# Reordering the four quarter-blocks in each seven-product weight piece, with the loads and quarter sums that read them

A Trainium2 kernel in Tile, reviewed for correctness before it was run.

## The reference

~~~python
import math
import jax, jax.numpy as jnp
from jax import lax
import numpy as np
D_MODEL = 2048
BATCH = 1
SEQ = 256
DEPTH = 1
HEAD_DIM = 128
A_Q_HEADS = 8
A_KV_HEADS = 2
A_GROUP = A_Q_HEADS // A_KV_HEADS
A_HALF_WINDOW = 128
A_BLOCK = 128
B_PATTERNS = ((128, 1), (512, 4), (2048, 16))
B_N_GROUPS = len(B_PATTERNS)
B_HEADS_PER_GROUP = 4
B_HEADS = B_N_GROUPS * B_HEADS_PER_GROUP
B_BLOCK = 64
N_BUCKETS = 32
MAX_DISTANCE = 1024
N_BIAS_HEADS = A_Q_HEADS + B_HEADS
A_Q_W = A_Q_HEADS * HEAD_DIM
A_KV_W = A_KV_HEADS * HEAD_DIM
B_W = B_HEADS * HEAD_DIM
B_OUT_W = B_HEADS_PER_GROUP * HEAD_DIM
IN_PROJ_W = A_Q_W + 2 * A_KV_W + 3 * B_W + 2 * D_MODEL
D_FF = 11 * D_MODEL // 4
CONV_WIDTH = 3
PLE_DIM = 256
RMS_EPS = 1e-6
NEG_INF = -1e30
kernel_name = "hybrid_gated_window_dilated_encoder"
def rms_norm(x, g):
    xf = x.astype(jnp.float32)
    y = xf * lax.rsqrt(jnp.mean(xf * xf, axis=-1, keepdims=True) + RMS_EPS)
    return (y * g.astype(jnp.float32)).astype(x.dtype)
def t5_bucket(rel):
    half = N_BUCKETS // 2
    max_exact = half // 2
    n = jnp.abs(rel)
    side = jnp.where(rel > 0, half, 0)
    nf = jnp.maximum(n, 1).astype(jnp.float32)
    large = max_exact + (jnp.log(nf / max_exact) / math.log(MAX_DISTANCE / max_exact)
                         * (half - max_exact)).astype(jnp.int32)
    large = jnp.minimum(large, half - 1)
    return side + jnp.where(n < max_exact, n, large)
def band_bias(table, half_w, blk, dilation):
    rel = (jnp.arange(blk + 2 * half_w)[None, :] - half_w) - jnp.arange(blk)[:, None]
    b = table[t5_bucket(rel * dilation)]
    return jnp.transpose(b, (2, 0, 1))
def banded_attention(q, k, v, bias, half_w, blk, sink=None):
    n, hkv, g, L, hd = q.shape
    nb = -(-L // blk)
    lp = nb * blk
    kw = blk + 2 * half_w
    q = jnp.pad(q, ((0, 0), (0, 0), (0, 0), (0, lp - L), (0, 0)))
    pad_kv = ((0, 0), (0, 0), (half_w, lp - L + half_w), (0, 0))
    k = jnp.pad(k, pad_kv)
    v = jnp.pad(v, pad_kv)
    kidx = jnp.arange(nb)[:, None] * blk + jnp.arange(kw)[None, :]
    kb = jnp.take(k, kidx, axis=2)
    vb = jnp.take(v, kidx, axis=2)
    qb = q.reshape(n, hkv, g, nb, blk, hd)
    s = jnp.einsum('nhgbqd,nhbkd->nhgbqk', qb, kb).astype(jnp.float32) * (hd ** -0.5)
    s = s + bias[None, :, :, None].astype(jnp.float32)
    kpos = (kidx - half_w)[:, None, :]
    qpos = (jnp.arange(nb)[:, None] * blk + jnp.arange(blk)[None, :])[:, :, None]
    valid = (jnp.abs(kpos - qpos) <= half_w) & (kpos >= 0) & (kpos < L)
    s = jnp.where(valid, s, NEG_INF)
    m = jnp.max(s, axis=-1)
    if sink is not None:
        sk = sink.astype(jnp.float32)[None, :, :, None, None]
        m = jnp.maximum(m, sk)
    pexp = jnp.exp(s - m[..., None])
    denom = jnp.sum(pexp, axis=-1)
    if sink is not None:
        denom = denom + jnp.exp(sk - m)
    out = jnp.einsum('nhgbqk,nhbkd->nhgbqd', pexp.astype(v.dtype), vb).astype(jnp.float32)
    out = (out / denom[..., None]).astype(v.dtype)
    lse = m + jnp.log(denom)
    out = out.reshape(n, hkv, g, lp, hd)[:, :, :, :L]
    lse = lse.reshape(n, hkv, g, lp)[:, :, :, :L]
    return out, lse
def windowed_gqa(q, k, v, table, sink):
    b, s, _ = q.shape
    q = q.reshape(b, s, A_KV_HEADS, A_GROUP, HEAD_DIM).transpose(0, 2, 3, 1, 4)
    k = k.reshape(b, s, A_KV_HEADS, HEAD_DIM).transpose(0, 2, 1, 3)
    v = v.reshape(b, s, A_KV_HEADS, HEAD_DIM).transpose(0, 2, 1, 3)
    bias = band_bias(table[:, :A_Q_HEADS], A_HALF_WINDOW, A_BLOCK, 1).reshape(
        A_KV_HEADS, A_GROUP, A_BLOCK, A_BLOCK + 2 * A_HALF_WINDOW)
    out, _ = banded_attention(q, k, v, bias, A_HALF_WINDOW, A_BLOCK,
                              sink.reshape(A_KV_HEADS, A_GROUP))
    return out.transpose(0, 3, 1, 2, 4).reshape(b, s, A_Q_W)
def to_residue(t, dil):
    b, s, h, hd = t.shape
    return t.reshape(b, s // dil, dil, h, hd).transpose(0, 2, 3, 1, 4).reshape(b * dil, h, s // dil, hd)
def dilated_attention(q, k, v, table):
    b, s, _ = q.shape
    hg = B_HEADS_PER_GROUP
    qg = q.reshape(b, s, B_N_GROUPS, hg, HEAD_DIM)
    kg = k.reshape(b, s, B_N_GROUPS, hg, HEAD_DIM)
    vg = v.reshape(b, s, B_N_GROUPS, hg, HEAD_DIM)
    outs = []
    lses = []
    for gi, (window, dil) in enumerate(B_PATTERNS):
        half = window // (2 * dil)
        L = s // dil
        h0 = A_Q_HEADS + gi * hg
        bias = band_bias(table[:, h0:h0 + hg], half, B_BLOCK, dil)[:, None]
        o, lse = banded_attention(to_residue(qg[:, :, gi], dil)[:, :, None],
                                  to_residue(kg[:, :, gi], dil),
                                  to_residue(vg[:, :, gi], dil), bias, half, B_BLOCK)
        outs.append(o[:, :, 0].reshape(b, dil, hg, L, HEAD_DIM).transpose(0, 3, 1, 2, 4).reshape(b, s, hg, HEAD_DIM))
        lses.append(lse[:, :, 0].reshape(b, dil, hg, L).transpose(0, 3, 1, 2).reshape(b, s, hg))
    alpha = jax.nn.softmax(jnp.stack(lses, axis=0), axis=0)
    y = jnp.sum(alpha[..., None] * jnp.stack(outs, axis=0).astype(jnp.float32), axis=0)
    return y.astype(q.dtype).reshape(b, s, B_OUT_W)
def dwconv_centred(t, w, bias):
    pad = CONV_WIDTH // 2
    s = t.shape[1]
    tp = jnp.pad(t, ((0, 0), (pad, pad), (0, 0)))
    acc = tp[:, 0:s] * w[0]
    for j in range(1, CONV_WIDTH):
        acc = acc + tp[:, j:j + s] * w[j]
    return acc + bias
def setup_inputs(seed: int = 0) -> dict:
    key = jax.random.key(seed)
    ks = jax.random.split(key, 20)
    f32 = jnp.float32
    def nrm(k, shape, scale):
        return jax.random.normal(k, shape, f32) * scale
    def gain(k, shape):
        return 1.0 + 0.05 * jax.random.normal(k, shape, f32)
    return {
        "x": nrm(ks[0], (BATCH, SEQ, D_MODEL), 1.0),
        "p": nrm(ks[1], (DEPTH, BATCH, SEQ, PLE_DIM), 1.0),
        "rel_bias_table": nrm(ks[2], (N_BUCKETS, N_BIAS_HEADS), 0.5),
        "attn_norm": gain(ks[3], (DEPTH, D_MODEL)),
        "w_in": nrm(ks[4], (DEPTH, D_MODEL, IN_PROJ_W), D_MODEL ** -0.5),
        "sink_a": nrm(ks[5], (DEPTH, A_Q_HEADS), 0.5),
        "w_branch_a": nrm(ks[6], (DEPTH, A_Q_W, D_MODEL), A_Q_W ** -0.5),
        "w_branch_b": nrm(ks[7], (DEPTH, B_OUT_W, D_MODEL), B_OUT_W ** -0.5),
        "w_out": nrm(ks[8], (DEPTH, D_MODEL, D_MODEL), D_MODEL ** -0.5),
        "ffn_norm": gain(ks[9], (DEPTH, D_MODEL)),
        "w_ffn_gate": nrm(ks[10], (DEPTH, D_MODEL, D_FF), D_MODEL ** -0.5),
        "w_ffn_up": nrm(ks[11], (DEPTH, D_MODEL, D_FF), D_MODEL ** -0.5),
        "conv_w": nrm(ks[12], (DEPTH, CONV_WIDTH, D_FF), CONV_WIDTH ** -0.5),
        "conv_b": nrm(ks[13], (DEPTH, D_FF), 0.02),
        "w_ffn_down": nrm(ks[14], (DEPTH, D_FF, D_MODEL), D_FF ** -0.5),
        "ple_norm": gain(ks[15], (DEPTH, D_MODEL)),
        "w_ple_gate": nrm(ks[16], (DEPTH, D_MODEL, D_MODEL), D_MODEL ** -0.5),
        "w_ple_proj": nrm(ks[17], (DEPTH, PLE_DIM, D_MODEL), PLE_DIM ** -0.5),
        "final_norm": gain(ks[18], (D_MODEL,)),
    }
def reference(x, p, rel_bias_table, attn_norm, w_in, sink_a, w_branch_a, w_branch_b, w_out,
              ffn_norm, w_ffn_gate, w_ffn_up, conv_w, conv_b, w_ffn_down,
              ple_norm, w_ple_gate, w_ple_proj, final_norm):
    split_points = np.cumsum([A_Q_W, A_KV_W, A_KV_W, B_W, B_W, B_W, D_MODEL]).tolist()
    for i in range(DEPTH):
        h = rms_norm(x, attn_norm[i])
        proj = h @ w_in[i]
        qa, ka, va, qb, kb, vb, ga, gb = jnp.split(proj, split_points, axis=-1)
        ya = windowed_gqa(qa, ka, va, rel_bias_table, sink_a[i])
        yb = dilated_attention(qb, kb, vb, rel_bias_table)
        merged = jax.nn.sigmoid(ga) * (ya @ w_branch_a[i]) + jax.nn.sigmoid(gb) * (yb @ w_branch_b[i])
        x = x + merged @ w_out[i]
        hf = rms_norm(x, ffn_norm[i])
        g = dwconv_centred(hf @ w_ffn_gate[i], conv_w[i], conv_b[i])
        x = x + (jax.nn.gelu(g) * (hf @ w_ffn_up[i])) @ w_ffn_down[i]
        gate_p = jax.nn.sigmoid(rms_norm(x, ple_norm[i]) @ w_ple_gate[i])
        x = x + gate_p * (p[i] @ w_ple_proj[i])
    return rms_norm(x, final_norm)
_drawn_inputs = setup_inputs
def setup_inputs(seed=0):
    import zlib
    import numpy as np
    out = dict(_drawn_inputs(seed))
    spreads = {}
    factors = {'attn_norm': 6.223, 'sink_a': 8.0, 'conv_b': 25.226, 'ple_norm': 54.928, 'ffn_norm': 6.725}
    for name, (base, spread) in spreads.items():
        noise = np.random.default_rng([zlib.crc32(name.encode()), seed]).standard_normal(out[name].shape)
        drawn = base * np.exp(spread * noise) if base else spread * noise
        out[name] = __import__('jax').numpy.asarray(drawn.astype(out[name].dtype))
    for name, factor in factors.items():
        out[name] = (out[name] * factor).astype(out[name].dtype)
    return out
~~~

## The kernel before

This version passed the check below.

Parts that the change does not touch are left out, as marked.

~~~python
import math
from contextlib import ExitStack
import numpy as np
import concourse.bass as bass
import concourse.tile as tile
from concourse import mybir
from concourse._compat import with_exitstack
F32 = mybir.dt.float32
FR = mybir.dt.float32r
AF = mybir.ActivationFunctionType
ALU = mybir.AluOpType
AX = mybir.AxisListType
P = 128
T = 256
D = 2048
KC = D // P
HD = 128
QH, KVH = 8, 2
GRP = QH // KVH
HALF_A = 128
PATTERNS = ((128, 1), (512, 4), (2048, 16))
NG, HG = 3, 4
BH = NG * HG
NH = QH + BH
NBUCK = 32
MAXD = 1024
FF = 11 * D // 4
FC = FF // P
FHALF = FC // 2
EPS = 1e-6
NEG = -1e30
SCALE = HD ** -0.5
PIECE = 16
SUB = 8
QUARTERS = KC // 4
W4 = 4 * P
AW = 3 * P
BW = T + 1
HALVES = [slice(t * P, (t + 1) * P) for t in range(2)]
QA, KA, VA = 0, 8, 10
QB, KB, VB = 12, 24, 36
GA, GB = 48, 64
def _bucket(rel):
    half = NBUCK // 2
    exact = half // 2
    n = np.abs(rel)
    side = np.where(rel > 0, half, 0)
    nf = np.maximum(n, 1).astype(np.float64)
    large = exact + (np.log(nf / exact) / math.log(MAXD / exact) * (half - exact)).astype(np.int64)
    return side + np.where(n < exact, n, np.minimum(large, half - 1))
def _plan():
    def project(kind, i, n):
        jobs.append((kind, i, "w_in", n, 0, KC))
    jobs = []
    for g in range(KVH):
        project("k", g, KA + g)
    for h in range(FIRST - KVH):
        project("q", h, QA + h)
    jobs.append(("v", (0, 1), "w_in", (VA, VA + 1), 0, KC))
    for h in range(FIRST - KVH, QH):
        project("q", h, QA + h)
    def values(heads):
        jobs.append(("v", tuple(KVH + h for h in heads), "w_in", tuple(VB + h for h in heads), 0, KC))
    def keys(j, groups):
        for g in groups:
            project("k", KVH + g * HG + j, KB + g * HG + j)
    for j in range(HG):
        keys(j, [0] if j == 1 else range(NG))
        for g in range(NG):
            project("q", QH + g * HG + j, QB + g * HG + j)
        if j == 0:
            keys(1, range(1, NG))
            far = [g * HG + e for g in range(1, NG) for e in range(HG)]
            jobs.append(("v8", tuple(KVH + h for h in far), "w_in", tuple(VB + h for h in far), 0, KC))
            values(range(HG))
    def wide(kind, name, k0, count, first=0, quarters=range(QUARTERS)):
        for c in quarters:
            n = first + 4 * c
            jobs.append((kind, c + 2 * (kind == "pg"), name, tuple(range(n, n + 4)), k0, count))
    for quarters in ([0], [1], [2, 3]):
        for c in quarters:
            both = tuple(first + 4 * c + e for first in (GA, GB) for e in range(4))
            if not c:
                wide("ba", "w_branch_a", 0, QH, 0, [c])
            jobs.append(("gab", c, "w_in", both, 0, KC))
        for c in quarters:
            if c:
                wide("ba", "w_branch_a", 0, QH, 0, [c])
            wide("bb", "w_branch_b", 0, HG, 0, [c])
    for c in range(2):
        jobs.append(("o", c, "w_out", tuple(range(8 * c, 8 * c + 8)), 0, KC))
    jobs.append(("gg", 0, "w_ffn_gate", tuple(range(TOGETHER)), 0, KC))
    for half in range(2):
        for f in range(FHALF + 1):
            if f + half * FHALF < TOGETHER:
                pass
            elif f < FHALF:
                jobs.append(("g", half * FHALF + f, "w_ffn_gate", half * FHALF + f, 0, KC))
            if f:
                jobs.append(("u", half * FHALF + f - 1, "w_ffn_up", half * FHALF + f - 1, 0, KC))
        for c in range(2):
            jobs.append(("d%d" % half, c, "w_ffn_down", tuple(range(8 * c, 8 * c + 8)), half * FHALF, FHALF))
    wide("pp", "w_ple_proj", 0, 2)
    jobs.append(("pgs", 0, "w_ple_gate", tuple(range(8)), 0, KC))
    wide("pg", "w_ple_gate", 0, KC, 8, range(2))
    return jobs
TOGETHER = 3
AHEAD = 8 + 5 + 4 * 4
SAVED = 8
SPLIT = 4
ROWS = 7
SHL = 6
LATER = 4
WHOLE = (2, 3, 6, 7)
GATED = (1, 2, 3, 5)
FARS = (1, 2, 3, 5, 6)
MADE_AT = [(9, 1), (10, 8), (11, 14), (13, 4), (14, 12), (16, 14), (18, 2),
           (19, 4), (19, 9), (19, 14), (20, 8), (21, 3), (23, 8), (25, 8), (27, 12), (30, 0), (31, 14),
           (34, 0), (37, 0), (38, 4), (38, 11), (39, 2), (40, 6), (40, 12), (41, 3), (43, 4), (43, 11), (44, 5), (46, 0)]
def _pairs(kind, c):
    if kind == "pgs":
        return [0, 1, 4, 5, 2, 6, 7, 3], range(4, 8)
    if kind == "v8":
        return [0, 1, 2, 4, 3, 5, 6, 7], FARS
    if kind == "gab":
        return [0, 4, 1, 2, 6, 3, 5, 7], GATED
    if kind == "o":
        return ([2, 4, 5, 6, 7, 0, 1, 3] if c else [0, 1, 2, 4, 5, 6, 7, 3]), range(LATER, LATER + 4)
    if kind == "d1" and c == 1:
        return [5, 0, 1, 6, 2, 3, 7, 4, 8, 9, 10], range(5)
    return [8, 0, 1, 2, 3, 9, 4, 5, 6, 7, 10], range(SAVED)
FIRST = 7
START = FIRST + 1
_JOBS = _plan()
WARM = 9
_FAR = next(i for i, j in enumerate(_JOBS) if j[0] == "v8")
_PGS = next(i for i, j in enumerate(_JOBS) if j[0] == "pgs")
_HALF = next(i for i, j in enumerate(_JOBS) if j[0] == "g" and j[1] == FHALF)
def _stream():
    blocks = [(j[2], j[4] + k, j[3]) for k in range(KC) for j in _JOBS[:FIRST]]
    for kind, half, name, n, k0, count in _JOBS[FIRST:]:
        if isinstance(n, tuple) and len(n) == 8:
            order, seven = _pairs(kind, half)
            _EIGHT.update(range(len(blocks), len(blocks) + KC * len(order), PIECE))
            for m in order:
                if m in seven:
                    _SEVEN.append(len(blocks))
                each = [(2 * m + 1, n[4:] + n[:4]), (2 * m, n)] if m in seven else [(2 * m, n), (2 * m + 1, n)]
                blocks += [(name, k0 + k, c) for k, cs in each for c in cs]
            _ENDS[kind] = len(_SEVEN) - 1
            continue
        if kind == "gg":
            blocks += [(name, k, c) for h in range(0, KC, SUB) for c in n for k in range(h, h + SUB)]
            continue
        blocks += [(name, k, c) for k in range(k0, k0 + count) for c in (n if isinstance(n, tuple) else (n,))]
    return blocks
_SEVEN, _EIGHT, _ENDS = [], set(), {}
_BLOCKS = _stream()
_NPIECES = len(_BLOCKS) // PIECE
assert _NPIECES * PIECE == len(_BLOCKS)
def _whole(a):
    if _BLOCKS[a][0] == "w_in":
        return False
    return _BLOCKS[a][0] in ("w_out", "w_ple_gate") or (_BLOCKS[a + SUB][1] % FHALF) // 2 in WHOLE
def _splits():
    subs = [(int(a), n, None) for a, n in zip(np.cumsum([0, 1, 2, 5, 4]), (1, 2, 5, 4, 4))]
    for a in range(PIECE, len(_BLOCKS), PIECE):
        if a in _SEVEN:
            subs += [(a, PIECE, part) for part in range(4)]
        else:
            subs += [(a + o, SUB, None) for o in range(0, PIECE, SUB)]
    return subs
_SUBS = _splits()
_LAST = list(_ENDS.values())
_SUB_OF = {a + o: (i, o) for i, (a, n, part) in enumerate(_SUBS) if not part for o in range(n)}
@with_exitstack
def _encoder(ctx: ExitStack, tc, xt, pt, cols, table, onehot, mask, ident_in, last_gain, wts, xrows, out):
    nc = tc.nc
    const = ctx.enter_context(tc.tile_pool(name="const", bufs=1))
    wpool = ctx.enter_context(tc.tile_pool(name="wpool", bufs=1))
    big = ctx.enter_context(tc.tile_pool(name="big", bufs=2))
    dram = ctx.enter_context(tc.tile_pool(name="dram", bufs=1, space=bass.MemoryType.DRAM))
    ps = ctx.enter_context(tc.tile_pool(name="ps", bufs=1, space=bass.MemoryType.PSUM))
    x = const.tile([P, KC, T], F32, name="x")
    cl = const.tile([P, 4 * KC + 4 * FC + QH], F32, name="cl")
    nc.scalar.dma_start(cl[:, :KC], cols[:, :KC])
    nc.scalar.dma_start(x[:, 0:1, :], xt[:, 0:1, :])
    ident = const.tile([P, P], F32, name="ident")
    ones = const.tile([P, P], F32, name="ones")
    nc.vector.memset(ones, 1.0)
    mhalf = const.tile([P, 4], F32, name="mhalf")
    nc.vector.memset(mhalf, -0.5)
    warm = const.tile([P, 4], F32, name="warm")
    nc.scalar.activation(warm, mhalf, AF.Tanh)
    idle = ps.tile([P, P], F32, name="misc")
    for _ in range(WARM):
        nc.tensor.matmul(idle, ones, ones, start=True, stop=True)
    def gain(i, n):
        return cl[:, i * KC + n:i * KC + n + 1]
    def tap(i, f):
        return cl[:, 4 * KC + i * FC + f:4 * KC + i * FC + f + 1]
    sinks = cl[:, 4 * KC + 4 * FC:]
    keep = tc.keep_in_program_order
    raws, subs = {}, {}
    pairs_of, kept = {}, {}
    state = {"raw": 0, "sub": 0, "at": 0, "back": 0}
    held = {}
    def load(r, a=0, b=PIECE):
        src = wts[r].rearrange("p (b n) -> p b n", n=P)
        for h in range(a // SUB, -(-b // SUB)):
            c, d = max(a - h * SUB, 0), min(b - h * SUB, SUB)
            if c == 0:
                raws[2 * r + h] = wpool.tile([P, SUB, P], F32, name="raw", bufs=6)
            nc.sync.dma_start(raws[2 * r + h][:, c:d, :], src[:, h * SUB + c:h * SUB + d, :])
            state["raw"] = 2 * r + h + 1
    def load_all(i):
        while state["raw"] < min(i, 2 * _NPIECES):
            r, h = divmod(state["raw"], 2)
            seven = h and r * PIECE in _SEVEN
            load(r, h * SUB, h * SUB + (4 if seven else SUB))
            if seven and _whole(r * PIECE):
                nc.sync.dma_start(raws[2 * r + h][:, 4:, :], kept[_SEVEN.index(r * PIECE)][1])
    def split_to(i):
        while state["sub"] < min(i, len(_SUBS)):
            s = state["sub"]
            a, n, part = _SUBS[s]
            h, o = divmod(a, SUB)
            load_all(h + 6 + (part == 3))
            if part is None:
                src = raws[h][:, o:min(o + n, SUB), :]
            else:
                src = (raws[h + 1][:, :4, :], pairs_of.get(a), raws[h], raws[h + 1])[part]
            hi = wpool.tile(list(src.shape), FR, name="whi", bufs=4)
            lo = wpool.tile(list(src.shape), FR, name="wlo", bufs=4)
            nc.scalar.activation(hi, src, AF.Copy)
            ins = nc.vector.tensor_tensor(lo, src, hi.bitcast(F32), op=ALU.subtract)
            if a // PIECE * PIECE in _EIGHT:
                keep(ins)
            subs[s] = (hi, lo)
            state["sub"] = s + 1
            if part is not None:
                t2, t4 = raws[h + 1][:, 4:, :], raws[h + 1][:, :4, :]
            if part == 0 and not _whole(a):
                keep(nc.vector.tensor_tensor(t2, raws[h][:, :4, :], pairs_of[a][:, :4, :], op=ALU.add))
            if part == 1:
                keep(nc.vector.tensor_tensor(t4, raws[h][:, 4:, :], t2, op=ALU.add))
                j = _SEVEN.index(a)
                if all(not j <= e < j + (3 if j > _ENDS["gab"] else 2) for e in _LAST):
                    back()
    def quarters(j):
        src = wts[_SEVEN[j] // PIECE].rearrange("p (b n) -> p b n", n=P)
        two, one = two_sums(), row().rearrange("p (b n) -> p b n", n=P)
        held["quarters", j] = two, one
        keep(nc.gpsimd.dma_start(two, src[:, SUB:, :]))
        keep(nc.gpsimd.dma_start(one, src[:, :4, :]))
    def sums_of_quarters(j):
        two, one = held.pop(("quarters", j))
        b11, b12 = two[:, :4, :], two[:, 4:, :]
        todo = [(b11, b12, b11), (b12, one, b12), (one, one, b11)]
        tiles = [two, one]
        if not _whole(_SEVEN[j]):
            todo.pop()
            tiles.pop()
        for dst, p, q in todo:
            keep(nc.vector.tensor_tensor(dst, p, q, op=ALU.add))
        kept[j] = []
        for t in tiles:
            kept[j].append(dram.tile([P, t.shape[1], P], F32, name="kept%d" % j))
            keep(nc.gpsimd.dma_start(kept[j][-1], t))
    def sums_in_memory(j):
        c = T + 4 + len(kept)
        keep(nc.scalar.activation(edges[:, c:c + 1], mhalf[:, :1], AF.Copy))
        keep(nc.gpsimd.tensor_tensor(edges[:, c + 32:c + 33], edges[:, c:c + 1], mhalf[:, :1], op=ALU.mult))
        src = wts[_SEVEN[j] // PIECE].rearrange("p (b n) -> p b n", n=P)
        b22, b12 = src[:, :4, :], src[:, SUB + 4:, :]
        two = dram.tile([P, SUB, P], F32, name="kept%d" % j)
        kept[j] = [two]
        keep(nc.gpsimd.dma_start(two, src[:, SUB:, :]))
        if _whole(_SEVEN[j]):
            kept[j].append(dram.tile([P, 4, P], F32, name="kept%d" % j))
            keep(nc.gpsimd.dma_start(kept[j][1], b22))
        keep(nc.gpsimd.dma_start(two[:, :4, :], b12, accum_op=ALU.add))
        keep(nc.gpsimd.dma_start(two[:, 4:, :], b22, accum_op=ALU.add))
        if _whole(_SEVEN[j]):
            keep(nc.gpsimd.dma_start(kept[j][1], two[:, :4, :], accum_op=ALU.add))
    def early_row():
        return ap_.tile([P, W4], F32, name="row", tag="qf", bufs=4)
    def two_sums():
        return held["ff"].tile([P, SUB, P], F32, name="sums", bufs=3)
    def back():
        j = state["back"]
        t = two_sums() if "ff" in held else ap_.tile([P, SUB, P], F32, name="sums", tag="near", bufs=2)
        pairs_of[_SEVEN[j]] = t
        nc.sync.dma_start(t, kept[j][0])
        state["back"] = j + 1
    def firsts_to(end):
        while state["at"] < end:
            a = state["at"]
            s, o = _SUB_OF[a]
            b = min(end, _SUBS[s][0] + _SUBS[s][1])
            turned = s > 6 and s % 2 == 1
            parts = [(low, c) for low in (turned, not turned) for c in range(a, b)]
            if b == FIRST * KC:
                parts.sort(key=lambda p: p[1])
            for low, c in parts:
                k, e = divmod(c, FIRST)
                w, m = subs[s][low][:, o + c - a, :], hs[:, k, :]
                nc.tensor.matmul(firsts[e][:, T * low:], w, m[:, :2 * T - T * low], start=(k == 0 and not low),
                                 stop=(k == KC - 1 and low != turned), skip_group_check=True)
            state["at"] = b
            if b == _SUBS[s][0] + _SUBS[s][1]:
                del subs[s]
    def product(i, moving, n):
        acc = ps.tile([P, 2 * T], F32, name="acc", bufs=3)
        for g in range(n // SUB):
            eight(acc, lambda k: run_due(i, SUB * g + k), lambda k: moving(SUB * g + k), g == 0, g == n // SUB - 1)
        return acc
    def eight(acc, due_at, moving, first, last):
        s, _ = _SUB_OF[state["at"]]
        for p in range(2 * SUB):
            if p % 2 == 0:
                due_at(p // 2)
                split_to(s + 3)
            hi, lo = subs[s]
            k = p % SUB
            m = moving(k)
            if (p < SUB) == first:
                nc.tensor.matmul(acc, hi[:, k, :], m, start=(first and k == 0), stop=(last and k == SUB - 1),
                                 skip_group_check=True)
            else:
                nc.tensor.matmul(acc[:, T:], lo[:, k, :], m[:, :T], start=False, stop=False, skip_group_check=True)
        state["at"] += SUB
        del subs[s]
    def products_by_halves(i, moving):
        accs = []
        for g in range(2 * TOGETHER):
            h, e = divmod(g, TOGETHER)
            if h == 0:
                tag = "sp" if e < 2 else "acc"
                accs.append(ps.tile([P, 2 * T], F32, name="acc", tag=tag, bufs=2 if e < 2 else 3))
            eight(accs[e], lambda k: run_due(i, SUB * g + k), lambda k: moving(SUB * h + k), h == 0, h == 1)
        return accs
    def wide_product(i, still, n, w, tag, places=HALVES, late=0):
        accs = [ps.tile([P, W4], F32, name="acc", tag=tag, bufs=3 if tag == "acc" else 2) for _ in places]
        def step(k, t, hi, lo):
            xh, xl = (still(k)[:, c:c + T][:, places[t]] for c in (0, T))
            acc = accs[t][:, :w * P]
            nc.tensor.matmul(acc, xh, hi, start=(k == 0), stop=False)
            nc.tensor.matmul(acc, xh, lo, start=False, stop=False)
            nc.tensor.matmul(acc, xl, hi, start=False, stop=(k == n - 1 - t * late))
        later = []
        for k in range(n):
            run_due(i, k)
            b = state["at"]
            s, o = _SUB_OF[b]
            split_to(s + 3)
            hi, lo = (m[:, o:o + w, :] for m in subs[s])
            step(k, 0, hi, lo)
            if k < n - late:
                step(k, 1, hi, lo)
            else:
                later.append((k, 1, hi, lo))
            state["at"] = b + w
            if o == _SUBS[s][1] - w:
                del subs[s]
        def rest(side=None):
            acc, c = (accs[1][:, :T], 0) if side is None else (side, T // P)
            for e, (k, t, hi, lo) in enumerate(later):
                xh, xl = (still(k)[:, c:c + T][:, places[t]] for c in (0, T))
                for i, (xs, ws) in enumerate(((xh, hi), (xh, lo), (xl, hi))):
                    nc.tensor.matmul(acc, xs, ws[:, c:c + T // P, :], start=(side is not None and e + i == 0),
                                     stop=(e + i == len(later) + 1), skip_group_check=True)
        return accs, rest
    def seven_product(i, order, seven, still, sums, tags, done):
        bank = {}
        def of(name):
            if name not in bank:
                tag = tags[name]
                bank[name] = ps.tile([P, W4], F32, name="acc", tag=tag, bufs={"acc": 3, "misc": 1}.get(tag, 2))
            return bank[name]
        seen, uses = {}, {}
        for m in order:
            for name in ("p2", "p3", "p4") + (("p1", "p5", "p6", "p7") if m in seven else ("p2", "p3", "p4", "c22", "c22")):
                uses[name] = uses.get(name, 0) + 1
        def step(name, pair, hi, lo):
            xh, xl = pair
            seen[name] = e = seen.get(name, 0) + 1
            acc = of(name)
            nc.tensor.matmul(acc, xh, hi, start=(e == 1), stop=False)
            nc.tensor.matmul(acc, xh, lo, start=False, stop=False)
            nc.tensor.matmul(acc, xl, hi, start=False, stop=(e == uses[name]))
# ... lines 392 to 394 left out
        for m in order:
            b = state["at"]
            s, _ = _SUB_OF[b]
            if m in seven:
                each = ([("p1", a(2 * m, 0), 0, 0)],
                        [("p5", sums(m, 0), 1, 0), ("p7", sums(m, 2), 1, 4)],
                        [("p3", sums(m, 3), 2, 0), ("p2", a(2 * m + 1, 0), 2, 4)],
                        [("p4", a(2 * m + 1, 1), 3, 0), ("p6", sums(m, 1), 3, 4)])
            else:
                each = [[(name, a(2 * m + e, t), e, o) for name, t, o in (("p2", 0, 0), ("p3", 0, 4), ("p4", 1, 0),
                                                                         ("c22", 1, 4))] for e in range(2)]
            for e, steps in enumerate(each):
                if m not in seven or e % 2 == 0:
                    run_due(i, k)
                    k += 1
# ... lines 410 to 413 left out
                del subs[s + part]
            state["at"] = b + PIECE
            if m == [e for e in order if e in seven][-1]:
                done(bank)
        return bank
    sc = ctx.enter_context(tc.tile_pool(name="sc", bufs=2))
    def gather(acc, scale=1.0, u=None, keep=lambda ins: ins):
        t = sc.tile([P, T], F32, name="t")
        keep(nc.scalar.activation(t, acc[:, T:], AF.Copy, scale=scale))
        if u is None:
            u = sc.tile([P, T], F32, name="u")
# ... lines 425 to 428 left out
        return u
    def halves(dst, src):
        hi, lo = dst[:, :T], dst[:, T:]
        if len(src.shape) == 3:
            hi, lo = (a.rearrange("p (i e) -> p i e", e=2) for a in (hi, lo))
        nc.scalar.activation(hi, src, AF.Copy)
        nc.vector.tensor_tensor(lo, src, hi.bitcast(F32), op=ALU.subtract)
    def gained(dst, src, g):
        nc.scalar.activation(dst[:, :T], src, AF.Copy, scale=g)
        nc.vector.scalar_tensor_tensor(dst[:, T:], src, g, dst[:, :T].bitcast(F32),
                                       op0=ALU.mult, op1=ALU.subtract)
    def sums(total, columns):
        s = ps.tile([P, len(columns)], F32, name="misc")
# ... lines 442 to 444 left out
    def rowsums(parts):
        s = sc.tile([P, 2], F32, name="sum")
        keep(nc.vector.tensor_reduce(s, parts, axis=AX.X, op=ALU.add))
        return s
    def root(s, n):
        v = sc.tile([P, n], F32, name="rv", bufs=2)
        nc.vector.tensor_scalar(v, s, 1.0 / D, EPS, op0=ALU.mult, op1=ALU.add)
        r = sc.tile([P, n], F32, name="rr", bufs=3)
        nc.gpsimd.tensor_tensor(r, v, mhalf[:, :n], op=ALU.pow)
        return r
    def norm(s, n):
        r = root(s, n)
        dg = sc.tile([P, T], F32, name="rdg", bufs=1)
# ... lines 458 to 460 left out
    def spread(dg):
        b = ps.tile([P, T], F32, name="misc")
        nc.tensor.matmul(b, ones, dg, start=True, stop=True)
        return b
    def rms(i, total, key, n):
        def ask():
            rc[key], dg = norm(total(), n)
            def tell():
                b = spread(dg)
                rt[key] = sc.tile([P, T], F32, name="rms")
# ... lines 471 to 481 left out
    ap_ = att.enter_context(tc.tile_pool(name="att", bufs=2))
    yab = ap_.tile([P, (QH + HG) * 2 * T + P], FR, name="yab", bufs=1)
    yab = yab[:, 40:40 + (QH + HG) * 2 * T].rearrange("p (k t) -> p k t", t=2 * T)
    hs = big.tile([P, KC, 2 * T], FR, name="mov", bufs=1)
    edges = sc.tile([P, 2 * T + 4], F32, name="edges", bufs=1)
    edged, tot = [edges[:, e:e + T + 2] for e in (0, T + 2)], edges[:, :T]
    hb0 = big.tile([P, GRP, AW], F32, name="hb0", tag="b0", bufs=1)
    shared = big.tile([P, KC - SPLIT, 2 * T], FR, name="merged", tag="b1", bufs=1)
# ... lines 490 to 494 left out
    oh = ap_.tile([NBUCK, 2 * T], F32, name="oh", tag="near", bufs=2)
    tb = sc.tile([NBUCK, NH], F32, name="tb", bufs=1)
    mk = ap_.tile([NH, 2 * T], F32, name="mk", tag="s1", bufs=2)
    order = [(0, 1), (0, 0, 1), (0, 1, 3), (0, 3, SUB), (1, 2), (0, SUB, 12), (0, 12, PIECE), (2, 3)]
    chunk = 3
    for r in range(1, FIRST):
        need = -(-((r + 1) * PIECE) // FIRST)
        mid = (chunk + need + 1) // 2
        order += [(chunk, mid), (r, 0, SUB), (mid, need), (r, SUB, PIECE)]
        chunk = need
    for step in order:
        if len(step) == 3:
            load(*step)
        elif step[0]:
            nc.sync.dma_start(x[:, step[0]:step[1], :], xt[:, step[0]:step[1], :])
    nc.sync.dma_start(cl[:, KC:], cols[:, KC:])
    nc.sync.dma_start(ident, ident_in)
    nc.sync.dma_start(oh, onehot)
    nc.sync.dma_start(tb, table)
    nc.sync.dma_start(mk, mask)
    ohr = ap_.tile([NBUCK, 2 * T], FR, name="ohr", tag="near", bufs=2)
    tbs = sc.tile([NBUCK, 2, NH], FR, name="tbs", tag="u", bufs=2)
    squares = ap_.tile([P, 4, T], F32, name="squares", tag="s3", bufs=1)
    def square(c):
        q = ap_.tile([P, 4, T], F32, name="sq4", tag=("v", "vf")[c % 2], bufs=1) if c else squares
# ... lines 520 to 522 left out
    firsts = [ps.tile([P, 2 * T], F32, name="first", tag=tag, bufs=3 if tag == "acc" else 2)
# ... lines 524 to 544 left out
    b = ps.tile([NH, 2 * T], F32, name="misc")
    for e in range(2):
        nc.tensor.matmul(b, tbs[:, e], ohr, start=(e == 0), stop=(e == 1))
    rows = ap_.tile([NH, 2 * T], F32, name="rows", tag="s1", bufs=2)
    keep(nc.vector.tensor_tensor(rows, b, mk, op=ALU.add))
    hold = dram.tile([NH, 2 * T], F32, name="hold")
    nc.sync.dma_start(hold, rows)
    def bias(h0, n):
        if h0 < QH:
# ... lines 554 to 556 left out
        else:
            dst, lines, skip = hbc[:, h0 - QH - HG:h0 - QH - HG + n, :], [[2, P]], 1
        nc.sync.dma_start(dst, bass.AP(tensor=hold.tensor, offset=hold.offset + h0 * 2 * T + skip,
                                       ap=lines + [[2 * T, n], [1, dst.shape[-1]]]))
    def view(a, offset, *dims):
# ... lines 562 to 570 left out
    def scores(heads, y):
        n = len(heads)
        wide = T if n == 1 else 2 * T
        s = ap_.tile([P, 2, wide], F32, name="s", tag="s%d" % n, bufs=2 if n == 1 else 1)
        if n > 1:
            sp = ps.tile([P, 2, T], F32, name="sp", bufs=2)
# ... lines 577 to 584 left out
        sp = ps.tile([P, 2, T], F32, name="sp", bufs=2)
# ... lines 586 to 591 left out
        mx = ap_.tile([P, 2], F32, name="mx")
        nc.vector.tensor_reduce(mx, s, axis=AX.X, op=ALU.max)
        nm = ap_.tile([P, 2], F32, name="nm")
# ... lines 595 to 599 left out
        den = ap_.tile([P, 2], F32, name="den")
        for t in range(2):
            nc.scalar.activation(s[:, t, :], s[:, t, :], AF.Exp, bias=nm[:, t:t + 1], accum_out=den[:, t:t + 1])
        if n == 1:
            es = ap_.tile([P, 2], F32, name="es")
            nc.scalar.activation(es, nm, AF.Exp, bias=sk)
            nc.vector.tensor_tensor(den, den, es, op=ALU.add)
        rd = ap_.tile([P, 2], F32, name="rd")
# ... lines 608 to 611 left out
    def turn(s):
        n = s.shape[-1] // P
        near = ap_.tile([P, 2, 2, T], FR, name="near", bufs=2)
        far = ap_.tile([P, 2, T], F32, name="far", bufs=1) if n > 2 else None
        for c in range(0, n, 2):
            p = ps.tile([P, 2, T], F32, name="pt", bufs=2)
# ... lines 618 to 626 left out
    def values(w, heads, y):
        near, far = w
        o = ps.tile([P, T], F32, name="misc")
# ... lines 630 to 658 left out
    def after(job, i, acc, u=None):
        ff = held.get("ff")
        kind, n = job[0], job[1]
        if kind in ("q", "k", "v"):
            if kind == "v":
# ... lines 664 to 666 left out
                if near:
                    v = ap_.tile([P, 2, 2, w], FR, name="v", bufs=1)
                else:
                    v = ap_.tile([P, 2, w], F32, name="vf", bufs=1)
# ... lines 671 to 684 left out
            if near:
                r = ap_.tile([P, 2 * T], FR, name=kind + "f", bufs=4 if kind == "q" else 2)
# ... lines 687 to 693 left out
            else:
                r = ap_.tile([P, T], F32, name=kind, bufs=2 if kind == "q" else 5)
# ... lines 696 to 705 left out
        elif kind == "g":
            u, e = gather(acc), edged[n % 2]
            mid, c = view(e, 1 + P, (-P, 2), (1, P)), ff.tile([P, T], F32, name="c", bufs=3)
# ... lines 709 to 716 left out
        elif kind == "u":
# ... lines 718 to 720 left out
            if f < 2 * SAVED:
                if f % 2 == 0:
                    held["two"] = ff.tile([P, 2, T], F32, name="two", tag="row", bufs=ROWS)
# ... lines 724 to 743 left out
    def sums_of_input(m, first=False):
        spare = None
        if first:
            both = ap_.tile([P, 2, W4], F32, name="vf", bufs=1)
# ... lines 748 to 774 left out
    def row():
        return held["ff"].tile([P, W4], F32, name="row", bufs=ROWS)
    def quarter(n, t, c):
        return res[:, t, (2 * n + c) * W4:(2 * n + c + 1) * W4]
    def to_residual(n, t, c, a):
        keep(nc.gpsimd.dma_start(quarter(n, t, c), a, accum_op=ALU.add))
    def spread_sums(n, bank, end):
        u = row()
# ... lines 783 to 800 left out
    def layered(pr):
        held["ps"] = held["ff"].tile([P, 2, 2 * T], FR, name="pw", tag="sums", bufs=3)
# ... lines 803 to 812 left out
    def features():
        held["hf"] = big.tile([P, KC, 2 * T], FR, name="mov", bufs=1)
    def flip(n, dst, norm):
        p = ps.tile([P, 2, T], F32, name="pt", bufs=2)
# ... lines 817 to 843 left out
    def merge(n, e, m):
        late = n == QUARTERS - 1
        p = ps.tile([P, 2, T], F32, name="pt", tag="acc" if late else "pt", bufs=3 if late else 2)
# ... lines 847 to 880 left out
    def last_gates(n, acc, rest):
# ... lines 882 to 884 left out
        other = ps.tile([P, T], F32, name="acc", tag="acc", bufs=3)
# ... lines 886 to 900 left out
    def so_far():
        e = held["so"] = sc.tile([P, 2], F32, name="sum")
        nc.vector.tensor_reduce(e, held["ss3"][:, :, :QUARTERS - 1], axis=AX.X, op=ALU.add)
        nc.vector.tensor_scalar(e, e, D * EPS, None, op0=ALU.add)
    def last_root(t):
        r = sc.tile([P, 1], F32, name="rr", bufs=3)
        v = sc.tile([P, 1], F32, name="rv", bufs=2)
        nc.vector.tensor_tensor(v, held["ss3"][:, t, QUARTERS - 1:], held["so"][:, t:t + 1], op=ALU.add)
        nc.gpsimd.tensor_tensor(r, v, mhalf[:, :1], op=ALU.pow)
        return r
    def finish(t, r, tail):
        whole = res[:, t, :]
        a, b = 768, D - W4
        if t:
            ends = (a, a + T, b)
            for c, d in zip(ends, ends[1:]):
                keep(nc.vector.tensor_scalar(whole[:, c:d], whole[:, c:d], r, None, op0=ALU.mult))
                nc.sync.dma_start(rows_of[t][:, c:d], whole[:, c:d])
            keep(nc.scalar.activation(whole[:, :a], whole[:, :a], AF.Copy, scale=r))
            nc.scalar.dma_start(rows_of[t][:, :a], whole[:, :a])
            keep(nc.vector.tensor_scalar(tail, tail, r, None, op0=ALU.mult))
            nc.sync.dma_start(rows_of[t][:, b:], tail)
            return
        keep(nc.vector.tensor_scalar(tail, tail, r, None, op0=ALU.mult))
        nc.sync.dma_start(rows_of[t][:, b:], tail)
        keep(nc.scalar.activation(whole[:, :a], whole[:, :a], AF.Copy, scale=r))
        nc.sync.dma_start(rows_of[t][:, :a], whole[:, :a])
        keep(nc.scalar.activation(whole[:, a:b], whole[:, a:b], AF.Copy, scale=r))
        nc.sync.dma_start(rows_of[t][:, a:b], whole[:, a:b])
    rows_of = [bass.AP(tensor=out.tensor, offset=out.offset + t * D, ap=[[2 * D, P], [1, D]]) for t in range(2)]
    res = x.rearrange("p k t -> p (k t)").rearrange("p (t n) -> p t n", t=2)
# ... lines 932 to 943 left out
    for i, job in enumerate(_JOBS):
        kind, n, _, _, _, blocks = job
        if kind == "gab" and n == 0:
            held["rc"] = sc.tile([P, 2], F32, name="sum")
            nc.vector.tensor_scalar(held["rc"], rc[0][:, :2], 0.5, None, op0=ALU.mult)
        if kind == "gab" and n == 1:
            held["merged"] = [big.tile([P, SPLIT, 2 * T], FR, name="merged", tag="b0", bufs=1), shared]
        if kind == "o" and n == 0:
            att.close()
            ff = held["ff"] = ctx.enter_context(tc.tile_pool(name="ff", bufs=1))
            marks = ff.tile([P, 5, 2, QUARTERS], F32, name="marks")
# ... lines 955 to 959 left out
        if kind == "gg":
            nc.vector.memset(view(edges, 0, (T + 2, 2), (T + 1, 2)), 0.0)
            held["shl"] = [big.tile([P, 2, 4, k, P], FR, name="shl", tag=a, bufs=1)
# ... lines 963 to 971 left out
        if i == _FAR - 6:
            held["first"] = big.tile([P, SPLIT, 2 * T], FR, name="first", tag="b0", bufs=1)
# ... lines 974 to 992 left out
        if kind == "ba" and n == QUARTERS - 1:
            held["early"] = big.tile([P, 2, 4, QUARTERS, P], FR, name="early", tag="mov", bufs=1)
# ... lines 995 to 997 left out
        if kind == "gg" or (kind == "g" and n == FHALF):
            held["act"] = ff.tile([P, FHALF, 2 * T], FR, name="act")
        if kind == "d1" and n == 0:
            held["pl"] = big.tile([P, KC, 2 * T], FR, name="mov", bufs=1)
            pr = [ff.tile([P, T], F32, name="pr", tag="c", bufs=3) for _ in range(2)]
# ... lines 1003 to 1019 left out
        if kind == "pp" and n == 0:
            end = ff.tile([P, 4 * QUARTERS, W4], F32, name="end", tag="act")
# ... lines 1022 to 1024 left out
            held["late"] = big.tile([P, 2, 4, 4, P], FR, name="late", tag="b1", bufs=1)
# ... lines 1026 to 1035 left out
        if i < FIRST:
            firsts[i] = gather(firsts[i], SCALE if kind == "q" else 1.0,
                               ap_.tile([P, T], F32, name="first", tag="k" if i < 5 else "q", bufs=5 if i < 5 else 2),
# ... lines 1039 to 1048 left out
        elif kind in ("o", "d0", "d1", "gab", "pgs", "v8"):
# ... lines 1050 to 1059 left out
            if kind == "gab":
                if n == 0:
                    pass
                elif n < QUARTERS - 1:
                    th = ap_.tile([P, 2, 2, W4], F32, name="th", tag="v", bufs=1)
                    held["th", n] = {"ga": [th[:, 0, t] for t in range(2)], "gb": [th[:, 1, t] for t in range(2)]}
                else:
                    th = ap_.tile([P, 2, W4], F32, name="th", tag="s3", bufs=1)
                    held["th", n] = {"ga": [th[:, t] for t in range(2)],
                                     "gb": [ap_.tile([P, W4], F32, name="th", tag="s1", bufs=2) for t in range(2)]}
            th = held.get(("th", "pp" if kind == "pgs" else n))
            def first_gate(bank):
                t4 = ap_.tile([P, 2, 2, W4], F32, name="th", tag="v", bufs=1)
# ... lines 1073 to 1094 left out
        elif kind in ("ba", "bb"):
            if kind == "ba":
                held["m"] = ap_.tile([P, 2, W4], F32, name="m", tag="vf", bufs=1)
# ... lines 1098 to 1138 left out
def _layout(inputs):
    f = np.float32
    w = {n: np.asarray(inputs[n])[0] for n in ("w_in", "w_branch_a", "w_branch_b", "w_out", "w_ffn_gate",
                                                "w_ffn_up", "w_ffn_down", "w_ple_gate", "w_ple_proj")}
    wts = np.empty((_NPIECES, P, PIECE, P), f)
    for i, (name, k, n) in enumerate(_BLOCKS):
        wts[i // PIECE, :, i % PIECE, :] = w[name][k * P:(k + 1) * P, n * P:(n + 1) * P]
    feats = lambda a: np.asarray(a).reshape(-1, P).T
    twins = np.arange(T).reshape(P, 2).T.reshape(T)
# ... lines 1148 to 1162 left out
    return {
        "xt": xt, "pt": pt, "cols": cols,
        "table": np.asarray(inputs["rel_bias_table"]), "onehot": onehot, "mask": mask, "ident": np.eye(P, dtype=f),
        "last_gain": np.broadcast_to(np.asarray(inputs["final_norm"]), (P, D)), "wts": wts.reshape(_NPIECES, P, PIECE * P),
        "xrows": x.reshape(2, P, D),
    }
def kernel(**inputs):
# ... lines 1170 to 1173 left out
    for name, a in _layout(inputs).items():
        a = np.ascontiguousarray(a)
        arrays[f"in_{name}"] = a
        args.append(nc.dram_tensor(f"in_{name}", a.shape, mybir.dt.from_np(a.dtype), kind="ExternalInput").ap())
    args.append(nc.dram_tensor("out_0", (2, P, D), F32, kind="ExternalOutput").ap())
# ... lines 1179 to 1184 left out
~~~

## The change

Each sixteen-block weight piece for a seven-product pair is now stored in DRAM as B11, B12, B22, B21 instead of B22, B21, B11, B12. B11, B12, B22 then lie next to each other, so the sums B11+B12 and B12+B22 made in memory need one accumulating DMA over eight blocks instead of two over four. The loader swaps the two halves of such a piece, so the SBUF tiles keep the content and order that the split and matmul code expects.

~~~diff
--- before.py
+++ after.py
@@ -144,9 +144,9 @@
             _EIGHT.update(range(len(blocks), len(blocks) + KC * len(order), PIECE))
             for m in order:
                 if m in seven:
                     _SEVEN.append(len(blocks))
-                each = [(2 * m + 1, n[4:] + n[:4]), (2 * m, n)] if m in seven else [(2 * m, n), (2 * m + 1, n)]
+                each = [(2 * m, n), (2 * m + 1, n[4:] + n[:4] if m in seven else n)]
                 blocks += [(name, k0 + k, c) for k, cs in each for c in cs]
             _ENDS[kind] = len(_SEVEN) - 1
             continue
         if kind == "gg":
@@ -210,9 +210,10 @@
         for h in range(a // SUB, -(-b // SUB)):
             c, d = max(a - h * SUB, 0), min(b - h * SUB, SUB)
             if c == 0:
                 raws[2 * r + h] = wpool.tile([P, SUB, P], F32, name="raw", bufs=6)
-            nc.sync.dma_start(raws[2 * r + h][:, c:d, :], src[:, h * SUB + c:h * SUB + d, :])
+            o = SUB * (1 - h if r * PIECE in _SEVEN else h)
+            nc.sync.dma_start(raws[2 * r + h][:, c:d, :], src[:, o + c:o + d, :])
             state["raw"] = 2 * r + h + 1
     def load_all(i):
         while state["raw"] < min(i, 2 * _NPIECES):
             r, h = divmod(state["raw"], 2)
@@ -250,10 +251,10 @@
     def quarters(j):
         src = wts[_SEVEN[j] // PIECE].rearrange("p (b n) -> p b n", n=P)
         two, one = two_sums(), row().rearrange("p (b n) -> p b n", n=P)
         held["quarters", j] = two, one
-        keep(nc.gpsimd.dma_start(two, src[:, SUB:, :]))
-        keep(nc.gpsimd.dma_start(one, src[:, :4, :]))
+        keep(nc.gpsimd.dma_start(two, src[:, :SUB, :]))
+        keep(nc.gpsimd.dma_start(one, src[:, SUB:SUB + 4, :]))
     def sums_of_quarters(j):
         two, one = held.pop(("quarters", j))
         b11, b12 = two[:, :4, :], two[:, 4:, :]
         todo = [(b11, b12, b11), (b12, one, b12), (one, one, b11)]
@@ -271,17 +272,15 @@
         c = T + 4 + len(kept)
         keep(nc.scalar.activation(edges[:, c:c + 1], mhalf[:, :1], AF.Copy))
         keep(nc.gpsimd.tensor_tensor(edges[:, c + 32:c + 33], edges[:, c:c + 1], mhalf[:, :1], op=ALU.mult))
         src = wts[_SEVEN[j] // PIECE].rearrange("p (b n) -> p b n", n=P)
-        b22, b12 = src[:, :4, :], src[:, SUB + 4:, :]
         two = dram.tile([P, SUB, P], F32, name="kept%d" % j)
         kept[j] = [two]
-        keep(nc.gpsimd.dma_start(two, src[:, SUB:, :]))
+        keep(nc.gpsimd.dma_start(two, src[:, :SUB, :]))
         if _whole(_SEVEN[j]):
             kept[j].append(dram.tile([P, 4, P], F32, name="kept%d" % j))
-            keep(nc.gpsimd.dma_start(kept[j][1], b22))
-        keep(nc.gpsimd.dma_start(two[:, :4, :], b12, accum_op=ALU.add))
-        keep(nc.gpsimd.dma_start(two[:, 4:, :], b22, accum_op=ALU.add))
+            keep(nc.gpsimd.dma_start(kept[j][1], src[:, SUB:SUB + 4, :]))
+        keep(nc.gpsimd.dma_start(two, src[:, 4:SUB + 4, :], accum_op=ALU.add))
         if _whole(_SEVEN[j]):
             keep(nc.gpsimd.dma_start(kept[j][1], two[:, :4, :], accum_op=ALU.add))
     def early_row():
         return ap_.tile([P, W4], F32, name="row", tag="qf", bufs=4)
~~~

## The check

The check is the build for the chip, then a run in the instruction-level simulator with its race detector on. The run must end, and the outputs must be finite and agree with the reference within bounds. The ways it can end:

A. it passes
B. a data race: two accesses to the same memory (SBUF, PSUM or DRAM) that nothing orders, a PSUM bank conflict among them
C. a semaphore race: a wait that different increments can meet, or an increment or clear that is not ordered with a wait and can change what the wait sees
D. deadlock or hang: instructions wait on each other for ever, whether the build finds the cycle, the simulator stops, or the run times out
E. NaN or inf turns up in an output or on the way
F. wrong values: finite, but they differ from the reference by more than the check allows
G. a read of memory that was never written or still holds another tile's data, or an access out of bounds
H. the build refuses the kernel: no space, an operand or instruction that the hardware rules do not allow, or a check of the builder such as low-precision accumulation
I. the chip stops the program with an error

## The review, before the run

The main risk is a consumer that still assumes the old block order, so each reader of a seven piece is traced.

**Stream order.** For m in `seven`, `each` now gives row 2m with `n`, then row 2m+1 with `n[4:] + n[:4]`. Positions 0–3 are B11, 4–7 B12, 8–11 B22 and 12–15 B21. The conditional binds as `(n[4:] + n[:4]) if m in seven else n`, so the other pairs keep their order. `_layout` fills `wts` from `_BLOCKS`, so the host data follows. The weight sums are all additions. `p4` also takes plain C21 products from pairs outside `seven`, so no sign by position on the stored weights is needed.

**Load.** `o = SUB * (1 - h if r * PIECE in _SEVEN else h)` parses as intended.
- For h=0 in a seven piece, `raws[2r]` reads src 8–15: B22, B21.
- For h=1, `load_all` calls `load(r, 8, 12)`. That gives c=0, d=4, o=0, so `raws[2r+1][:, :4]` reads B11.
- Both match the old SBUF contents. The upper half of `raws[2r+1]` is still filled from `kept[..][1]`, or by the Vector add into `t2`.
- The opening pieces, below FIRST, are not in `_SEVEN`, so o = 8h and their partial loads are unchanged.

**Split and matmul.** The four parts still carry B11; the pair of sums; B22 with B21; and T4 with T2. The `p1`, `p5`/`p7`, `p3`/`p2` and `p4`/`p6` offsets in `seven_product` agree with them.

**`_whole`.** This reader is not edited and uses `_BLOCKS[a + SUB][1]`, which moves from row k0+2m to k0+2m+1. With FHALF=22 and k0 of 0 or 22, `% FHALF` gives 2m+1, at most 21, and `// 2` is still m. `w_in`, `w_out` and `w_ple_gate` are decided by name. The set of whole pieces is the same.

**`quarters`.** `two` takes src 0–7 (B11, B12) and `one` takes 8–11 (B22). `sums_of_quarters` sees what it saw before.

**`sums_in_memory`.** This place deserves the least trust.
- `two` starts as B11, B12. Adding `src[:, 4:SUB + 4, :]`, which is B12, B22, gives B11+B12 and B12+B22. The addend is the unmodified input, so there is no overlap with the destination and no dependence on the order inside the DMA.
- `kept[j][1]` starts as B22 and then adds `two[:, :4, :]`, giving B11+B12+B22. The old code made the same sums.
- Tile orders the plain write of `two`, the accumulate, the later read and `back()`'s load through the DRAM tile. The Trainium skill's page "DMA: Bandwidth & Descriptors" warns that an accumulate beside another access of its bytes loses writes. The tracked dependence and its completion wait close that here.
- Each destination element is named once. Shapes agree at [128, 8, 128], fp32 on both sides, issued from GpSimd as an accumulate requires.
- The contiguous run grows from 512 to 1024 elements. The same page gives 2048 as the collective-compute element limit on trn2, so it fits. A contiguous destination with a strided source already occurs in the `kept[j][1]` accumulate.
- The deepest source index is 11 of 16, so nothing is out of bounds.

**Slots and order.** No tile, tag or `bufs` count changes. First writes of `raw`, `sums` and `row` tiles come in the same order. One kept DMA goes away per call, which only shortens the GpSimd chain, and the pacing columns in `edges` still depend on `len(kept)`. No new wait cycle appears. Semaphores are all Tile's.

**PSUM and numerics.** No matmul, start/stop flag or bank changes. Each sum has the same two addends as before, so rounding is the same.

What remains is a reader in the omitted lines that hard-codes the old positions, or a builder limit on longer accumulate runs. Neither is suggested by the code shown.

A 93%, B 1%, C 0.5%, D 1%, E 0.5%, F 2%, G 0.5%, H 1%, I 0.5%.

Forecast: A.

## The result

The version passed the check. It also gave the right result on a Trainium2 chip.

## Which parts matter

Each of these was run through the same check:

- the change without its part at lines 214 to 214 (from `nc.sync.dma_start(raws[2 * r + h][:, c:d, :], src[:, h * SUB + c:h * S`) of the kernel before: gave wrong values ("output 0 (1, 256, 2048): relative error 1.344e+00 (under 2e-2 is asked for); farthest at (0, 28, 582): 4.100194931030273 for -2.340178966522217")
- the change without its part at lines 254 to 255 (from `keep(nc.gpsimd.dma_start(two, src[:, SUB:, :]))`) of the kernel before: gave wrong values ("output 0 (1, 256, 2048): relative error 1.005e+00 (under 2e-2 is asked for); farthest at (0, 253, 349): 3.1433825492858887 for -2.669060707092285")
- the change without its part at lines 275 to 283 (from `b22, b12 = src[:, :4, :], src[:, SUB + 4:, :]`) of the kernel before: gave wrong values ("output 0 (1, 256, 2048): relative error 1.243e+00 (under 2e-2 is asked for); farthest at (0, 225, 1159): 1.8732318878173828 for -4.142542362213135")

## Why

The change permutes the blocks of a seven piece in DRAM and moves the three shown readers that DMA from them by position. It passed the check with the race detector on, and three of its four parts were each shown to be needed.

**Stored order.** `each = [(2 * m, n), (2 * m + 1, n[4:] + n[:4] if m in seven else n)]` makes a seven piece B11, B12, B22, B21. `_layout` fills `wts` by walking `_BLOCKS`, so data and index come from one list. Leaving out this line alone was not run. By the code, the readers would then take B22, B21 for B11, B12.

**Loader.** `o = SUB * (1 - h if r * PIECE in _SEVEN else h)` swaps the halves only for seven pieces. The first half-tile holds B22, B21 and the first four blocks of the second hold B11, as before the change. Without the swap, the first half-tile would get B11, B12 and the second B22. The shapes are equal, so nothing is refused; the run gave wrong values, relative error 1.344e+00.

**Quarters in SBUF.** `sums_of_quarters` names `two[:, :4, :]` B11, `two[:, 4:, :]` B12 and `one` B22. The new sources `src[:, :SUB, :]` and `src[:, SUB:SUB + 4, :]` deliver those. With the old sources it would get B22, B21 and B11. That run gave wrong values, 1.005e+00.

**Sums in memory.** The copy puts B11, B12 in `two`. The accumulate `keep(nc.gpsimd.dma_start(two, src[:, 4:SUB + 4, :], accum_op=ALU.add))` adds B12, B22, which gives B11+B12 and B12+B22. The addend is in `wts`, not in `two`, so the sum does not depend on the order within the transfer. `kept[j][1]` starts as B22 and adds B11+B12. Each element gets the same addends as in the old code. With the old body on the new layout, `two` would become B22+B21 and B21+B11; that run gave wrong values, 1.243e+00.

**Order of the accesses.** The copy, the accumulate, the read of `two[:, :4, :]` and the later load in `back()` all go through a DRAM pool tile, so Tile adds the waits between them. `keep` holds the GpSimd issue order. The Trainium skill's page "DMA: Bandwidth & Descriptors" says that an accumulate needs the earlier DMA's semaphore, because nothing else protects its destination. No race was reported.

**The unedited reader.** `_whole` looks at `_BLOCKS[a + SUB][1]`, whose row is now 2m+1 above the start of the half instead of 2m. `% FHALF) // 2` still gives m, since `FHALF` is 22 and 2m+1 is at most 21. A test that used the row itself, or an exact even row, could have changed the set of whole pieces and with it the number of kept tiles.

**What is not settled.** The left-out parts were removed one at a time, and the printed error is for the whole output, so the runs do not say which products went wrong in each. The runs do not measure whether one accumulate over eight blocks is faster than two over four. The code shown has no accumulate with a longer contiguous source run than 1024 elements, so the runs say nothing of one.

## On a chip

The simulator pass leaves open whether accumulating DMAs with real timing keep every addition. This version also gave the right result on a Trainium2 chip, as the result states; that does not show every possible timing.

## The review in hindsight

The forecast was right. The deciding step was to write out the four stored positions once, "Positions 0–3 are B11, 4–7 B12, 8–11 B22 and 12–15 B21", and carry them through `load`, `quarters` and `sums_in_memory`. The runs confirm that all three readers had to move. The check of `_whole` mattered as well: it is the shown reader that depends on the order and was not edited, and the review worked it out with 2m+1 at most 21.

One sentence does not carry its conclusion: "`p4` also takes plain C21 products from pairs outside `seven`, so no sign by position on the stored weights is needed." The second half does not follow from the first. The sound argument is shorter: the loader and the sums hand the split exactly the blocks it had before, so whatever signs the stationary side uses are unaffected. The forecast did not rest on the weak sentence.

## What to carry to other kernels

When a change permutes data in DRAM, write down the new position of each block and check every reader against it, including predicates that look up a row or index by position and were not edited. Equal-shaped blocks in the wrong order can build and run: each of the three runs with one reader left on the old layout ended in finite wrong values with a relative error above 1. When two accumulating DMAs become one, check that the source does not overlap the destination, that each destination element is named once, and that the earlier write is waited for.
